# A change to a kernel

A Trainium2 kernel in Tile for eight cores. Each change is traced through the code before it is run; then its result is given, and at the end why.

## The inputs

From the reference program:

~~~python
D_MODEL = 1024
BATCH = 1
SEQ = 256
DEPTH = 2
GRID_W = 64
CTX_LEN = 256
N_Q_HEADS = 8
N_KV_HEADS = 2
HEAD_DIM = 128
ATTN_WIDTH = N_Q_HEADS * HEAD_DIM
KV_WIDTH = N_KV_HEADS * HEAD_DIM
ROPE_AXIS_DIM = HEAD_DIM // 2
ROPE_THETA = 10000.0
Q_BLOCK = 128
SGU_GROUPS = 8
SGU_WIDTH = 512
SGU_CHUNK = 128
FOURIER_GROUPS = 4
FOURIER_WIDTH = 512
N_BRANCHES = 3
FFN_HIDDEN = -(-8 * D_MODEL // (3 * 256)) * 256
Q_END = ATTN_WIDTH
K_END = Q_END + KV_WIDTH
V_END = K_END + KV_WIDTH
SGU_END = V_END + 2 * SGU_WIDTH
FOURIER_END = SGU_END + FOURIER_WIDTH
IN_WIDTH = FOURIER_END + N_BRANCHES * D_MODEL
DEEPNORM_ALPHA = (2 * DEPTH) ** 0.25
DEEPNORM_BETA = (8 * DEPTH) ** -0.25
LN_EPS = 1e-6
RMS_EPS = 1e-6
kernel_name = 'hybrid_gated_attn_gmlp_fourier_dit_block'
_drawn_inputs = setup_float32
def setup_float32(seed: int = 0) -> dict:
    key = jax.random.key(0)
    ks = jax.random.split(key, 24)
    f32 = jnp.float32
    L, D = DEPTH, D_MODEL
    def nrm(k, shape, scale):
        return jax.random.normal(k, shape, f32) * scale
    return {
        'x': nrm(ks[0], (BATCH, SEQ, D), 1.0),
        'c': nrm(ks[1], (BATCH, D), 1.0),
        'ctx': nrm(ks[2], (BATCH, CTX_LEN, D), 1.0),
        'c_ctx': nrm(ks[3], (D,), 1.0),
        'w_ada': nrm(ks[4], (L, D, 6 * D), D ** -0.5),
        'b_ada': nrm(ks[5], (L, 6 * D), 0.01),
        'w_in': nrm(ks[6], (L, D, IN_WIDTH), D ** -0.5),
        'q_gain': 1.0 + nrm(ks[7], (L, HEAD_DIM), 0.02),
        'k_gain': 1.0 + nrm(ks[8], (L, HEAD_DIM), 0.02),
        'sgu_ln_g': 1.0 + nrm(ks[9], (L, SGU_WIDTH), 0.02),
        'sgu_ln_b': nrm(ks[10], (L, SGU_WIDTH), 0.02),
        'w_spatial': nrm(ks[11], (L, SGU_GROUPS, SGU_CHUNK, SGU_CHUNK), SGU_CHUNK ** -0.5),
        'b_spatial': 1.0 + nrm(ks[12], (L, SGU_GROUPS, SGU_CHUNK), 0.02),
        'w_br_attn': nrm(ks[13], (L, ATTN_WIDTH, D), ATTN_WIDTH ** -0.5),
        'w_br_sgu': nrm(ks[14], (L, SGU_WIDTH, D), SGU_WIDTH ** -0.5),
        'w_br_fourier': nrm(ks[15], (L, FOURIER_WIDTH, D), FOURIER_WIDTH ** -0.5),
        'w_out': nrm(ks[16], (L, D, D), D ** -0.5 * DEEPNORM_BETA),
        'ln1_g': 1.0 + nrm(ks[17], (L, D), 0.02),
        'ln1_b': nrm(ks[18], (L, D), 0.02),
        'w_up': nrm(ks[19], (L, D, 2 * FFN_HIDDEN), D ** -0.5),
        'w_down': nrm(ks[20], (L, FFN_HIDDEN, D), FFN_HIDDEN ** -0.5 * DEEPNORM_BETA),
        'ln2_g': 1.0 + nrm(ks[21], (L, D), 0.02),
        'ln2_b': nrm(ks[22], (L, D), 0.02),
    }
def setup_float32(seed=0):
    import zlib
    import numpy as np
    out = dict(_drawn_inputs(seed))
    spreads = {}
    factors = {'ctx': 5.416,
     'b_ada': 5.879,
     'q_gain': 22.561,
     'k_gain': 23.517,
     'sgu_ln_g': 23.731,
     'sgu_ln_b': 25.307,
     'b_spatial': 25.374}
    for name, (base, spread) in spreads.items():
        noise = np.random.default_rng([zlib.crc32(name.encode()), seed]).standard_normal(out[name].shape)
        drawn = base * np.exp(spread * noise) if base else spread * noise
        out[name] = __import__('jax').numpy.asarray(drawn.astype(out[name].dtype))
    for name, factor in factors.items():
        out[name] = (out[name] * factor).astype(out[name].dtype)
    return out
def setup_inputs():
    return {k: jnp.asarray(v).astype(jnp.bfloat16) for k, v in setup_float32(0).items()}
~~~

## The kernel

This version passes the check below. Parts that the changes do not touch are left out, as marked.

~~~python
import math
import ml_dtypes
import numpy as np
import concourse.bass as bass
from concourse import mybir
from concourse.kernels.custom_comms.mesh import tile_mesh_allgather_device, tile_mesh_alltoall_device
G8 = [list(range(8))]
ALL = ("core_a", "core_b", "hbm")
BF = mybir.dt.bfloat16
F32 = mybir.dt.float32
I32 = mybir.dt.int32
ACT = mybir.ActivationFunctionType
OP = mybir.AluOpType
AX = mybir.AxisListType
ALPHA = 4.0 ** 0.25
HID = 352
# ... lines 17 to 32 left out
def _tables():
# ... lines 34 to 42 left out
    rope = cs.reshape(2, 128, 2, 128).transpose(1, 0, 2, 3)
    a = 2 * np.pi * np.outer(np.arange(128), np.arange(128)) / 128
    chan = np.concatenate([np.cos(a), -np.sin(a)], axis=1) / np.sqrt(128.0)
    b = 2 * np.pi * np.outer(t, t) / 256
    tok = np.stack([np.cos(b), np.sin(b)], axis=1) / np.sqrt(256.0)
    tok = tok.reshape(2, 128, 2, 2, 128).transpose(3, 1, 0, 2, 4)
    return rope, chan, tok
class Stream:
    pass
def kernel(tc, ins, outs):
    nc = tc.nc
    out = outs[0]
# ... lines 55 to 68 stand in the diff
        cst = es.enter_context(tc.tile_pool(name="cst", bufs=1))
        wk = es.enter_context(tc.tile_pool(name="wk", bufs=2))
        w1 = es.enter_context(tc.tile_pool(name="w1", bufs=1))
        pz = es.enter_context(tc.tile_pool(name="pz", bufs=1, space=bass.MemoryType.PSUM))
# ... lines 73 to 83 left out
        mm = PE.matmul
        hist = []
        depth = [4]
        def wdma(dst, src):
            d = nc.sync.dma_start(out=dst, in_=src)
            if len(hist) >= depth[0]:
                tc.add_manual_dep(d.ins, hist[-depth[0]].ins.name, mybir.DependencyInfo(mybir.DependencyClass.Sync, mybir.DependencyReason.DATA), reason="pace")
            hist.append(d)
            return d
        def adma(dst, src):
            return nc.scalar.dma_start(out=dst, in_=src)
        def sdma(dst, src):
            return nc.sync.dma_start(out=dst, in_=src)
        def load(shape, src, name, dt=BF, how=wdma, pool=None, tag=None):
            t = (pool or cst).tile(shape, dt, name=name, tag=tag or name)
            how(t[:], src)
            return t
        w_in = ins["w_in"]
        Ws = [Stream(), Stream()]
        def blk(l, dst, off, n, pieces=2):
            src = w_in[l, :, bass.ds(off, n)].rearrange("(k p) f -> p k f", p=128)
# ... lines 105 to 123 left out
        def load_g(l):
            Ws[l].g = []
            for b in range(3):
                t = cst.tile([128, 8, 128], BF, name=f"wg{l}{b}")
                blk(l, t[:], pid * 128 + 3072 + 1024 * b, 128)
                Ws[l].g.append(t)
        def load_br(l):
            W = Ws[l]
            W.brf = load([128, 4, 128], ins["w_br_fourier"][l].rearrange("(k p) f -> p k f", p=128), f"wbrf{l}")
            W.brs = cst.tile([128, 8, 128], BF, name=f"wbrs{l}")
            for h in range(2):
                wdma(W.brs[64 * h:64 * h + 64], ins["w_br_sgu"][l].rearrange("(k p) f -> p k f", p=64))
            W.bra = cst.tile([128, 8, 128], BF, name=f"wbra{l}")
            src = ins["w_br_attn"][l].rearrange("(k p) f -> p k f", p=128)
# ... lines 138 to 140 left out
        def load_up(l):
            W = Ws[l]
            W.up = [cst.tile([128, 8, HID], BF, name=f"wup{l}{h}") for h in range(2)]
# ... lines 144 to 146 left out
        def load_down(l):
            W = Ws[l]
            W.down = cst.tile([128, 3, 1024], BF, name=f"wdown{l}")
            src = ins["w_down"][l, 0:256, :].rearrange("(k p) f -> p k f", p=128)
            wdma(W.down[:, 0, :], src[:, 0])
            wdma(W.down[:, 1, :], src[:, 1])
            wdma(W.down[0:96, 2, :], ins["w_down"][l, 256:352, :])
        def load_ada(l, c0, n, name, **k):
            t = (k.pop("pool", None) or cst).tile([128, n], BF, name=name, tag=k["tag"])
            for i in range(0, n, 1024):
                wdma(t[:, i:i + 1024], ins["w_ada"][l, :, c0 + i:c0 + i + 1024])
            return t
# ... lines 159 to 167 stand in the diff
        sdma(cc[:, 0:1], ins["c"].rearrange("o p -> p o"))
        sdma(cc[:, 1:2], ins["c_ctx"].rearrange("(p o) -> p o", o=1))
        xraw = w1.tile([128, 2, 1024], BF, name="xraw", tag="aallx")
        for n in range(2):
# ... lines 172 to 210 stand in the diff
        MAGIC = float(0x5F3759DF)
        def rsqrt(dst, var, eps, n, tag):
            xe = wk.tile([128, n], F32, name="rs_xe", tag=tag + "xe")
            V.tensor_scalar(out=xe[:], in0=var, scalar1=eps, scalar2=None, op0=OP.add)
            y = wk.tile([128, n], F32, name="rs_y", tag=tag + "y")
            V.tensor_scalar(out=y[:].bitcast(I32), in0=xe[:].bitcast(I32), scalar1=-0.5, scalar2=MAGIC, op0=OP.mult, op1=OP.add)
            t = wk.tile([128, n], F32, name="rs_t", tag=tag + "t")
            for it in range(2):
                V.tensor_tensor(out=t[:], in0=y[:], in1=y[:], op=OP.mult)
                V.scalar_tensor_tensor(out=t[:], in0=t[:], scalar=-0.5, in1=xe[:], op0=OP.mult, op1=OP.mult)
                V.scalar_tensor_tensor(out=dst if it == 1 else y[:], in0=t[:], scalar=1.5, in1=y[:], op0=OP.add, op1=OP.mult)
# ... lines 222 to 228 stand in the diff
        X.raw, C.raw = xraw, craw
        def ln_pre_stats(s):
            st = cst.tile([128, 2, 2, 6], F32, name=f"st{s.n}")
            s.ag = cst.tile([128, 2, 2], F32, name=f"ag{s.n}")
            s.rs = cst.tile([128, 2], F32, name=f"rs0{s.n}")
            for n in range(2):
                for h in range(2):
                    V.bn_stats(out=st[:, n, h, :], in_=s.raw[:, n, 512 * h:512 * h + 512])
            for n in range(2):
                V.bn_aggr(out=s.ag[:, n, :], in_=st[:, n, :, :].rearrange("p a b -> p (a b)"))
            rsqrt(s.rs[:], s.ag[:, :, 1], 1e-6, 2, "r2")
        def ln_pre_stats_act(s):
            s.ag = cst.tile([128, 2, 2], F32, name=f"ag{s.n}")
            s.rs = cst.tile([128, 2], F32, name=f"rs0{s.n}")
            sm = cst.tile([128, 2, 2], F32, name=f"sm0{s.n}")
            jk = w1.tile([128, 1024], BF, name="jk", tag="sndc")
# ... lines 245 to 269 stand in the diff
        def own_state():
            for s in (X, C):
# ... lines 272 to 278 stand in the diff
            V.tensor_copy(dst[:], tp[:])
        mod = [cst.tile([128, 48, 2], F32, name=f"mod{l}") for l in range(2)]
        mpend = []
        def mod_mm(l, wt, b0, b1):
            n = (b1 - b0) * 2
            ps = bank("modps")
            for b in range(b0, b1):
                mm(ps[:, 2 * (b - b0):2 * (b - b0) + 2], lhsT=wt[:, (b - b0) * 128:(b - b0 + 1) * 128], rhs=sil[:], start=True, stop=True)
            snd = w1.tile([128, n], F32, name="mods", tag="mods")
            S.copy(out=snd[:], in_=ps[:, :n])
            rcv = w1.tile([128, 8, n], F32, name="modr", tag="modr")
            tile_mesh_allgather_device(tc, rcv[:], snd[:], "R p f -> S p R f", replica_groups=G8, stream="m")
            mpend.append((l, b0, b1, rcv))
        def mod_fin():
            l, b0, b1, rcv = mpend.pop(0)
            m = mod[l][:, b0:b1, :].rearrange("p b c -> p (b c)")
            V.tensor_reduce(out=m, in_=rcv[:].rearrange("p r f -> p f r"), axis=AX.X, op=OP.add)
            V.tensor_tensor(out=mod[l][:, b0:b1, :], in0=mod[l][:, b0:b1, :],
                            in1=bada[:, l * 48 + b0:l * 48 + b1].unsqueeze(2).to_broadcast([128, b1 - b0, 2]), op=OP.add)
            for v in range(6):
                lo, hi = v * 8, v * 8 + 8
                if lo >= b0 and hi <= b1:
                    if v in (1, 4):
                        V.tensor_scalar(out=mod[l][:, lo:hi, :], in0=mod[l][:, lo:hi, :], scalar1=1.0, scalar2=None, op0=OP.add)
                    elif v in (2, 5):
# ... lines 304 to 328 stand in the diff
            q = L[l]
# ... lines 330 to 363 stand in the diff
                s.zv, s.zk = z[:, :, 0:128], z[:, :, 128:256]
        def sumsq(ss, z, j):
            sq = wk.tile([128, 128], BF, name="sq", tag="sqj")
            for n in range(2):
                S.activation(out=sq[:], in_=z[:, n, :], func=ACT.Square, scale=128.0 ** -0.5, accum_out=ss[:, j, n:n + 1])
        def k_out(s, l, qk, rr):
            q = L[l]
# ... lines 371 to 377 stand in the diff
            S.copy(out=L[l].v[:, 2 * s.i:2 * s.i + 2, :], in_=s.zv)
# ... lines 379 to 385 stand in the diff
            s.rq = w1.tile([128, 2], F32, name="rq", tag="rq" + s.n)
# ... lines 387 to 396 stand in the diff
            t1 = w1.tile([128, 2, 256], F32, name="t1", tag="t1")
            t2 = w1.tile([128, 2, 256], F32, name="t2", tag="t2")
            zin = s.z[:, :, 128:384]
            cg, sg = (t[:].rearrange("p n a d -> p n (a d)") for t in (q.cg, q.sg))
            V.tensor_tensor(out=t1[:], in0=zin, in1=cg, op=OP.mult)
# ... lines 402 to 412 stand in the diff
            rr = w1.tile([128, 2], F32, name="rr1", tag="rr1")
            z = s.zq if a else s.zk
            sumsq(ss, z, 0)
            qk = w1.tile([128, 2, 2, 128], BF, name="qk", tag="qk")
            V.tensor_tensor(out=qk[:, :, a], in0=z, in1=K.gains[l][:, a:a + 1].to_broadcast([128, 2, 128]), op=OP.mult)
            if a:
                q_out(s, qk)
            rsqrt(rr[:], ss[:, 0], 1e-6, 2, "rk")
            if a:
                q_scale(s, rr[:])
# ... lines 423 to 438 stand in the diff
            tile_mesh_allgather_device(tc, s.vall[:].rearrange("p r a b -> p r (a b)"), s.vst[:].rearrange("p a b -> p (a b)"), "R p f -> S p R f", replica_groups=G8, stream=s.n)
        def fourier_a(s, l):
            W = Ws[l]
# ... lines 442 to 448 stand in the diff
            s.fT = wk.tile([128, 256], BF, name="fT", tag="fT")
            S.copy(out=s.fT[:], in_=ps[:, 0:256])
        def fourier_c(s, l):
            fT = s.fT
# ... lines 453 to 471 stand in the diff
            V.tensor_tensor(out=vn[:], in0=vn[:], in1=q.sln[:, 0:1, :].to_broadcast([128, 2, 64]), op=OP.mult)
            vb = w1.tile([128, 2, 64], BF, name="vb", tag="vb")
            V.tensor_tensor(out=vb[:], in0=vn[:], in1=q.sln[:, 1:2, :].to_broadcast([128, 2, 64]), op=OP.add)
            ps = bank("mixps")
            mm(ps[:, 0:128], lhsT=q.wspT[:], rhs=vb[:].rearrange("p n f -> p (n f)"), start=True, stop=True)
# ... lines 477 to 484 stand in the diff
            q = L[l]
            s.k0, s.nk = (0, 512) if s.i == 0 else (256, 256)
            nk = s.nk
            s.sc = zbank("sps")
            for n in range(2):
                mm(s.sc[:, n, 0:nk], lhsT=s.qT[:, 128 * n:128 * n + 128], rhs=q.kT[:, s.k0:s.k0 + nk], start=True, stop=True)
            mx = wk.tile([128, 2], F32, name="mx", tag="mx")
            nb = wk.tile([128, 2], F32, name="nb", tag="nb")
            s.pe = w1.tile([128, 2, 512], BF, name="pexp", tag="pexp")
            s.sm = wk.tile([128, 2], F32, name="sm", tag="sm")
            for n in range(2):
                V.tensor_reduce(out=mx[:, n:n + 1], in_=s.sc[:, n, 0:nk], axis=AX.X, op=OP.max)
                V.scalar_tensor_tensor(out=nb[:, n:n + 1], in0=mx[:, n:n + 1], scalar=-1.0, in1=s.rq[:, n:n + 1], op0=OP.mult, op1=OP.mult)
                S.activation(out=s.pe[:, n, 0:nk], in_=s.sc[:, n, 0:nk], func=ACT.Exp, bias=nb[:, n:n + 1], scale=s.rq[:, n:n + 1], accum_out=s.sm[:, n:n + 1])
        def att_p(s, l):
            q = L[l]
            nk, nt = s.nk, s.nk // 128
            pT = w1.tile([128, 4, 256], BF, name="pT", tag="pT")
# ... lines 503 to 512 stand in the diff
            a = w1.tile([128, 256], BF, name="aT", tag="aT" + s.n)
# ... lines 514 to 526 stand in the diff
            pfa = bank("mf")
            s.pfa = pfa
            for j in range(4):
                mm(pfa[:, 0:256], lhsT=W.brf[:, j, :], rhs=s.gfall[:, 2 * j:2 * j + 2, 128:256], start=(j == 0), stop=(j == 3))
# ... lines 531 to 535 left out
            m2 = wk.tile([128, 256], BF, name="m2", tag="m2")
# ... lines 537 to 541 left out
        def merge_b(s, l):
            W = Ws[l]
# ... lines 544 to 549 left out
        def scatter(s, lhs_tiles, rhs_tiles):
            snd = w1.tile([128, 8, 256], BF, name="snd", tag="snd" + s.n)
            nk = len(lhs_tiles)
            for n in range(2):
                for h in range(2):
                    ps = bank("dps")
# ... lines 556 to 562 left out
            s.rcv = w1.tile([128, 8, 256], BF, name="rcv", tag="rcv" + s.n)
            tile_mesh_alltoall_device(tc, s.rcv[:], snd[:], "R (S i) m f -> S (m i) R f", replica_groups=G8, stream=s.n)
        epsr = cst.tile([128, 2], F32, name="epsr")
        P.memset(epsr[:, 0:1], 0.0)
        P.memset(epsr[:, 1:2], 256e-6)
        def ln_stats(s, y, st):
            c = 4 * s.i
# ... lines 570 to 609 stand in the diff
            l2, v2 = (l, 3) if v == 2 else (l + 1, 0)
            shift, scale = mv(l2, v2, s.i), mv(l2, v2 + 1, s.i)
            tp = tbank("xn_t", [128, 2, 128])
            hh = w1.tile([128, 32, 8], BF, name="hh", tag="hh" + s.n)
# ... lines 614 to 628 stand in the diff
            for i, (o, w) in enumerate(KH):
# ... lines 630 to 636 stand in the diff
                V.tensor_tensor(out=hid[0:w, i, :], in0=ps[0:w, 256:512], in1=t[0:w], op=OP.mult)
            scatter(s, [hid[0:w, i, :] for i, (o, w) in enumerate(KH)], [W.down[0:w, i, :] for i, (o, w) in enumerate(KH)])
        sil = cst.tile([128, 2], BF, name="sil")
        silt = cst.tile([128, 2], F32, name="silt")
# ... lines 641 to 688 stand in the diff
        load_f(1)
        load_g(1)
        load_br(1)
        load_up(1)
        load_down(1)
# ... lines 694 to 700 stand in the diff
        mod_mm(1, ada1a, 0, 16)
        mod_mm(1, ada1b, 16, 48)
        mod_fin()
        mod_fin()
        ln_update(X, 0, 5)
        ffn(C, 0)
        layer_consts(1)
# ... lines 708 to 721 stand in the diff
        c_qk(1, 0)
        att_s(X, 1)
        merge_a(X, 1)
        att_p(X, 1)
        merge_b(X, 1)
        ln_update(X, 1, 2)
        ffn(X, 1)
        fin = ln_update(X, 1, 5, last=True)
# ... lines 730 to 735 left out
~~~

## The check

Each version is built for the chip and then run in the instruction-level simulator with its race detector on. The run must end, and the outputs must be finite and agree with the reference within bounds. A version can fail by a data race, a semaphore race, a deadlock, NaN or inf, wrong values, a read of memory that it has not written, or a refusal by the build. The simulator fills memory that was never written with NaN and refuses most reads of bytes that still belong to an earlier tile. Tile gives a tile its slot at its first write; tiles of one tag take their slots in the order in which the code first writes them, while other ready work may be reordered; a deadlock over slots is found when the kernel is built.

## Change 1, to the kernel above

~~~diff
--- before.py
+++ after.py
@@ -55,14 +55,14 @@
     V, S, P, PE = nc.vector, nc.scalar, nc.gpsimd, nc.tensor
     rope_np, chan_np, tok_np = _tables()
     bf = ml_dtypes.bfloat16
-    rope_d = nc.inline_tensor(np.ascontiguousarray(rope_np).astype(np.float32), name="rope_t")
-    chan_d = nc.inline_tensor(np.ascontiguousarray(chan_np).astype(bf), name="chan_t")
-    tok_d = nc.inline_tensor(np.ascontiguousarray(tok_np).astype(bf), name="tok_t")
-    id_d = nc.inline_tensor(np.eye(128).astype(bf), name="ident_b")
-    idf_d = nc.inline_tensor(np.eye(128).astype(np.float32), name="ident_f")
     j = np.arange(128)
     tokid = (j // 64) * 16 + j % 16
-    blk_d = nc.inline_tensor(np.ascontiguousarray((tokid[:, None] == tokid[None, :]) / 1024.0).astype(np.float32), name="blk_f")
+    blk_np = (tokid[:, None] == tokid[None, :]) / 1024.0
+    f32_np = np.concatenate([rope_np.reshape(128, 512), np.eye(128), blk_np], axis=1)
+    b16_np = np.concatenate([np.eye(128), chan_np], axis=1)
+    f32_d = nc.inline_tensor(np.ascontiguousarray(f32_np).astype(np.float32), name="f32_t")
+    b16_d = nc.inline_tensor(np.ascontiguousarray(b16_np).astype(bf), name="b16_t")
+    tok_d = nc.inline_tensor(np.ascontiguousarray(tok_np).astype(bf), name="tok_t")
     pid = nc.sync.partition_id()
     from contextlib import ExitStack
     with ExitStack() as es:
@@ -159,9 +159,7 @@
         def own_load(i, n):
             t = cst.tile([128, 256], BF, name=f"own{i}")
             src = ins[n][0, bass.ds(pid * 32, 32), :].rearrange("(i n) (q f) -> n q i f", n=2, q=4)
-            for m in range(2):
-                for q in range(4):
-                    sdma(t[64 * m + 16 * q:64 * m + 16 * q + 16, :], src[m, q])
+            sdma(t[:], src)
             return t
         K = Stream()
         cc = cst.tile([128, 2], BF, name="cc")
@@ -172,39 +170,41 @@
             sdma(xraw[:, n], ins["x"][0, 128 * n:128 * n + 128, :])
         ada0a = w1.tile([128, 2048], BF, name="ada0a", tag="rcvx")
         sdma(ada0a[:], ins["w_ada"][0, :, 0:2048])
-        ident = load([128, 128], id_d[:], "ident", how=adma)
+        b16 = load([128, 384], b16_d[:], "b16", how=adma)
+        ident, K.chan = b16[:, 0:128], b16[:, 128:384]
         brow = load([96, 128], ins["b_ada"].rearrange("l (k p) -> (l k) p", p=128), "brow", how=adma)
-        K.rope = load([128, 2, 2, 128], rope_d[:], "rope", F32, how=adma)
-        K.gains, K.sgw = [], []
-        for l in range(2):
-            t = cst.tile([128, 2, 128], BF, name=f"gain{l}")
-            for i, n in enumerate(["k_gain", "q_gain"]):
-                adma(t[:, i, :], ins[n][l:l + 1, :].to_broadcast([128, 128]))
-            K.gains.append(t)
-        for l in range(2):
-            t = cst.tile([128, 2, 64], BF, name=f"sglnrow{l}")
-            for i, n in enumerate(["sgu_ln_g", "sgu_ln_b"]):
-                adma(t[:, i, :], ins[n][l:l + 1, :].to_broadcast([128, 64]))
-            wsp = load([128, 128], ins["w_spatial"][l, 0], f"wsp{l}", how=adma)
-            bsp = load([128, 1], ins["b_spatial"][l].rearrange("o p -> p o"), f"bsp{l}", how=adma)
-            K.sgw.append((t, wsp, bsp))
+        f32t = load([128, 768], f32_d[:], "f32t", F32, how=adma)
+        K.rope = f32t[:, 0:512].rearrange("p (n e d) -> p n e d", n=2, e=2)
+        K.identf, K.blk = f32t[:, 512:640], f32t[:, 640:768]
+        gains = cst.tile([128, 2, 2, 128], BF, name="gains")
+        for i, n in enumerate(["k_gain", "q_gain"]):
+            adma(gains[:, :, i, :], ins[n][:, :].unsqueeze(0).to_broadcast([128, 2, 128]))
+        K.gains = [gains[:, 0], gains[:, 1]]
         craw = cst.tile([128, 2, 1024], BF, name="craw", tag="slot0")
         for n in range(2):
             wdma(craw[:, n], ins["ctx"][0, 128 * n:128 * n + 128, :])
         load_tok(0, "vkqus", 1)
         load_f(0)
-        K.chan = load([128, 256], chan_d[:], "chan", how=sdma)
+        sgln = cst.tile([128, 2, 2, 64], BF, name="sgln")
+        for i, n in enumerate(["sgu_ln_g", "sgu_ln_b"]):
+            sdma(sgln[:, :, i, :], ins[n][:, :].unsqueeze(0).to_broadcast([128, 2, 64]))
+        wsp = load([128, 2, 128], ins["w_spatial"].rearrange("l o p f -> p (l o) f"), "wsp", how=sdma)
+        bsp = cst.tile([128, 2], BF, name="bsp")
+        for l in range(2):
+            sdma(bsp[:, l:l + 1], ins["b_spatial"][l].rearrange("o p -> p o"))
+        K.sgw = [(sgln[:, l], wsp[:, l], bsp[:, l:l + 1]) for l in range(2)]
+        load_g(0)
         K.tokc = cst.tile([128, 2, 2, 128], BF, name="tokc")
         sdma(K.tokc[:], tok_d[bass.ds(pid % 2, 1)].rearrange("o p a b c -> p (o a) b c"))
-        load_g(0)
         ada0b = load_ada(0, 2048, 4096, "ada0b", tag="slot1")
-        K.identf = load([128, 128], idf_d[:], "identf", F32, how=sdma)
-        K.blk = load([128, 128], blk_d[:], "blkm", F32, how=sdma)
-        K.lnrow = cst.tile([64, 128], BF, name="lnrow")
-        for i, n in enumerate(["ln1_g", "ln1_b", "ln2_g", "ln2_b"]):
-            sdma(K.lnrow[16 * i:16 * i + 16], ins[n].rearrange("l (k p) -> (l k) p", p=128))
         depth[0] = 3
         load_br(0)
+        lnr = cst.tile([128, 2, 4, 256], BF, name="lnr")
+        for i, n in enumerate(["ln1_g", "ln1_b", "ln2_g", "ln2_b"]):
+            for l in range(2):
+                src = ins[n][l].rearrange("(q f) -> q f", q=4).unsqueeze(1).to_broadcast([4, 16, 256])
+                for m in range(2):
+                    sdma(lnr[64 * m:64 * m + 64, l, i, :], src)
         K.own = [own_load(0, "x"), own_load(1, "ctx")]
         load_up(0)
         load_down(0)
@@ -222,7 +222,7 @@
         stp = pst.tile([128, 512], F32, name="stp")
         def warm(n):
             for _ in range(n):
-                mm(stp[:, 128:512], lhsT=ident[:], rhs=ident[:].unsqueeze(1).to_broadcast([128, 3, 128]), start=True, stop=True)
+                mm(stp[:, 128:512], lhsT=ident, rhs=ident.unsqueeze(1).to_broadcast([128, 3, 128]), start=True, stop=True)
         X, C = Stream(), Stream()
         X.i, C.i = 0, 1
         X.n, C.n = "x", "c"
@@ -245,25 +245,34 @@
             for n in range(2):
                 S.activation(out=jk[:], in_=s.raw[:, n, :], func=ACT.Identity, scale=1.0 / 1024, accum_out=sm[:, 0, n:n + 1])
                 S.activation(out=jk[:], in_=s.raw[:, n, :], func=ACT.Square, scale=1.0 / 32, accum_out=sm[:, 1, n:n + 1])
-            V.tensor_copy(s.ag[:, :, 0], sm[:, 0, :])
-            V.tensor_tensor(out=s.ag[:, :, 1], in0=sm[:, 0, :], in1=sm[:, 0, :], op=OP.mult)
-            V.tensor_tensor(out=s.ag[:, :, 1], in0=sm[:, 1, :], in1=s.ag[:, :, 1], op=OP.subtract)
-            rsqrt(s.rs[:], s.ag[:, :, 1], 1e-6, 2, "r2")
+            s.sm = sm
+        def ln_pre_pool(s):
+            sm, m2 = s.sm, cst.tile([128, 2], F32, name="m2")
+            mh = cst.tile([128, 2], F32, name="mh")
+            P.memset(mh[:], -0.5)
+            P.tensor_tensor(out=m2[:], in0=sm[:, 0, :], in1=sm[:, 0, :], op=OP.mult)
+            P.tensor_tensor(out=m2[:], in0=sm[:, 1, :], in1=m2[:], op=OP.subtract)
+            P.tensor_scalar(out=m2[:], in0=m2[:], scalar1=1e-6, scalar2=None, op0=OP.add)
+            P.tensor_tensor(out=s.rs[:], in0=m2[:], in1=mh[:], op=OP.pow)
+            s.xn = w1.tile([128, 2, 1024], BF, name="xn", tag="gfall" + s.n)
+            for n in range(2):
+                P.tensor_scalar(out=s.xn[:, n, :], in0=s.raw[:, n, :], scalar1=sm[:, 0, n:n + 1], scalar2=s.rs[:, n:n + 1], op0=OP.subtract, op1=OP.mult)
         def ln_pre_xn(s):
             s.xn = w1.tile([128, 2, 1024], BF, name="xn", tag="gfall" + s.n)
             for n in range(2):
                 V.tensor_scalar(out=s.xn[:, n, :], in0=s.raw[:, n, :], scalar1=s.ag[:, n, 0:1], scalar2=s.rs[:, n:n + 1], op0=OP.subtract, op1=OP.mult)
         def h_first(s):
-            s.h = w1.tile([128, 256, 8], BF, name="h0", tag="hall" + s.n)
+            h0 = w1.tile([128, 2, 256, 4], BF, name="h0", tag="hall" + s.n)
+            s.hk = lambda k, a=0, b=256: h0[:, k // 4, a:b, k % 4]
             for n in range(2):
                 tp = tbank("h_t", [128, 8, 128])
                 for k in range(8):
-                    PE.transpose(tp[:, k, :], s.xn[:, n, k * 128:(k + 1) * 128], ident[:])
-                for k in range(8):
-                    o = s.h[:, 128 * n:128 * n + 128, k]
+                    PE.transpose(tp[:, k, :], s.xn[:, n, k * 128:(k + 1) * 128], ident)
+                for k in (0, 4, 1, 5, 2, 6, 3, 7):
+                    o = h0[:, k // 4, 128 * n:128 * n + 128, k % 4]
                     i = tp[:, k, :]
                     sc, sh = mod[0][:, 8 + k, s.i:s.i + 1], mod[0][:, k, s.i:s.i + 1]
-                    if n:
+                    if k >= 4:
                         S.activation(out=o, in_=i, func=ACT.Identity, bias=sh, scale=sc)
                     else:
                         V.tensor_scalar(out=o, in0=i, scalar1=sc, scalar2=sh, op0=OP.mult, op1=OP.add)
@@ -272,7 +281,6 @@
                 s.x = cst.tile([128, 256], F32, name=f"state{s.n}")
                 S.copy(out=s.x[:], in_=K.own[s.i][:])
         bada = cst.tile([128, 96], F32, name="bada")
-        lnv = cst.tile([128, 64], F32, name="lnv")
         def colvec(dst, rows, n):
             tp = tbank("cv", [128, n])
             PE.transpose(tp[:], rows[:], ident[0:n, 0:n])
@@ -304,25 +312,20 @@
                         V.tensor_scalar(out=mod[l][:, lo:hi, :], in0=mod[l][:, lo:hi, :], scalar1=0.5, scalar2=None, op0=OP.mult)
         def mv(l, v, c):
             return mod[l][:, 8 * v:8 * v + 8, c]
-        def lncol(i, l):
-            return lnv[:, 16 * i + 8 * l:16 * i + 8 * l + 8]
         rows = {}
         def rowvec(key, tag, col):
             e = w1.tile([128, 2, 2, 4, 16], F32, name="rv_e", tag="rv_e")
             for h in range(2):
-                P.tensor_copy(e[:, h], col[:, h::2].unsqueeze(1).unsqueeze(3).to_broadcast([128, 2, 4, 16]))
+                S.copy(out=e[:, h], in_=col[:, h::2].unsqueeze(1).unsqueeze(3).to_broadcast([128, 2, 4, 16]))
             ps = bank("rv_p")
             for h in range(2):
-                PE.transpose(ps[:, 128 * h:128 * h + 128], e[:, h].rearrange("p n q i -> p (n q i)"), K.identf[:])
+                PE.transpose(ps[:, 128 * h:128 * h + 128], e[:, h].rearrange("p n q i -> p (n q i)"), K.identf)
             t = cst.tile([128, 256], F32, name="row" + tag, tag=tag)
             S.copy(out=t[:], in_=ps[:, 0:256])
             rows[key] = t
         def gate_rows(l, v):
             for s in (X, C) if l == 0 else (X,):
                 rowvec((l, s.n, v), f"gr{s.n}{v}", mv(l, v, s.i))
-        def ln_rows(l, which):
-            for i in which:
-                rowvec((l, i), f"lnr{i}", lncol(i, l))
         L = [Stream(), Stream()]
         def layer_consts(l):
             g = K.gains[l]
@@ -330,34 +333,35 @@
             q.cg = cst.tile([128, 2, 2, 128], F32, name=f"cg{l}", tag="cg")
             q.sg = cst.tile([128, 2, 2, 128], F32, name=f"sg{l}", tag="sg")
             for n in range(2):
-                P.tensor_tensor(out=q.cg[:, n], in0=K.rope[:, n, 0:1, :].to_broadcast([128, 2, 128]), in1=g[:], op=OP.mult)
+                P.tensor_tensor(out=q.cg[:, n], in0=K.rope[:, n, 0:1, :].to_broadcast([128, 2, 128]), in1=g, op=OP.mult)
                 for e in range(2):
                     P.tensor_tensor(out=q.sg[:, n, :, e::2], in0=K.rope[:, n, 1:2, e::2].to_broadcast([128, 2, 64]), in1=g[:, :, (1 - e)::2], op=OP.mult)
             t, wsp, bsp = K.sgw[l]
             q.wspT = cst.tile([128, 128], BF, name=f"wspT{l}")
             q.bsp = cst.tile([128, 1], F32, name=f"bspf{l}")
-            P.tensor_scalar(out=q.bsp[:], in0=bsp[:], scalar1=0.5, scalar2=None, op0=OP.mult)
+            P.tensor_scalar(out=q.bsp[:], in0=bsp, scalar1=0.5, scalar2=None, op0=OP.mult)
             q.sln = t
             q.kT = cst.tile([128, 512], BF, name=f"kT{l}")
             q.v = cst.tile([128, 4, 128], BF, name=f"v{l}")
         def wsp_prep(l):
             tp = tbank("wsp_t", [128, 128])
-            PE.transpose(tp[:], K.sgw[l][1][:], ident[:])
+            PE.transpose(tp[:], K.sgw[l][1], ident)
             S.mul(out=L[l].wspT[:], in_=tp[:], mul=0.5)
+        KO = [(0, 4, 1, 5, 2, 6, 3, 7), tuple(range(8))]
         def z_mm(s, l):
             W = Ws[l]
             z = zbank("ztok")
             for n in range(2):
-                for k in range(8):
-                    mm(z[:, n, :], lhsT=s.h[:, 128 * n:128 * n + 128, k], rhs=W.tok[:, k, :], start=(k == 0), stop=(k == 7))
+                for k in KO[l]:
+                    mm(z[:, n, :], lhsT=s.hk(k, 128 * n, 128 * n + 128), rhs=W.tok[:, k, :], start=(k == KO[l][0]), stop=(k == KO[l][7]))
             s.zv, s.zk, s.zq, s.zs = (z[:, :, 128 * i:128 * i + 128] for i in range(4))
             s.z = z
         def z_half(s, l, half):
             W = Ws[l]
             z = bank("zhalf")[:].rearrange("p (n f) -> p n f", n=2)
             for n in range(2):
-                for k in range(8):
-                    mm(z[:, n, :], lhsT=s.h[:, 128 * n:128 * n + 128, k], rhs=W.tok[:, k, 256 * half:256 * half + 256], start=(k == 0), stop=(k == 7))
+                for k in KO[l]:
+                    mm(z[:, n, :], lhsT=s.hk(k, 128 * n, 128 * n + 128), rhs=W.tok[:, k, 256 * half:256 * half + 256], start=(k == KO[l][0]), stop=(k == KO[l][7]))
             if half:
                 s.zq, s.zs = z[:, :, 0:128], z[:, :, 128:256]
             else:
@@ -371,7 +375,7 @@
             tp = tbank("k_t", [128, 2, 128])
             for n in range(2):
                 V.tensor_scalar(out=qk[:, n, 0, :], in0=qk[:, n, 0, :], scalar1=rr[:, n:n + 1], scalar2=None, op0=OP.mult)
-                PE.transpose(tp[:, n, :], qk[:, n, 0, :], ident[:])
+                PE.transpose(tp[:, n, :], qk[:, n, 0, :], ident)
             kc = 256 * s.i
             S.copy(out=q.kT[:, kc:kc + 256], in_=tp[:].rearrange("p n d -> p (n d)"))
         def v_out(s, l):
@@ -379,7 +383,7 @@
         def q_out(s, qk):
             tp = tbank("q_t", [128, 2, 128])
             for n in range(2):
-                PE.transpose(tp[:, n, :], qk[:, n, 1, :], ident[:])
+                PE.transpose(tp[:, n, :], qk[:, n, 1, :], ident)
             s.qT = w1.tile([128, 256], BF, name="qT", tag="qT" + s.n)
             S.copy(out=s.qT[:], in_=tp[:].rearrange("p n d -> p (n d)"))
         def q_scale(s, rr):
@@ -387,10 +391,11 @@
             V.tensor_scalar(out=s.rq[:], in0=rr, scalar1=128.0 ** -0.5, scalar2=None, op0=OP.mult)
         def flat(t):
             return t.rearrange("p a b -> p (a b)")
-        def z_qk(l):
+        def z_qk(l, joint):
             s, q = X, L[l]
-            ss = wk.tile([128, 2, 2], F32, name="ss", tag="ss")
-            rr = w1.tile([128, 2, 2], F32, name="rr", tag="rr")
+            m = 3 if joint else 2
+            ss = wk.tile([128, m, 2], F32, name="ss", tag="ss")
+            rr = w1.tile([128, m, 2], F32, name="rr", tag="rr")
             sumsq(ss, s.zk, 0)
             sumsq(ss, s.zq, 1)
             qk = w1.tile([128, 2, 2, 128], BF, name="qk", tag="qk")
@@ -402,11 +407,22 @@
             for e in range(2):
                 V.tensor_tensor(out=t2[:, :, e::2], in0=zin[:, :, (1 - e)::2], in1=sg[:, :, e::2], op=OP.mult)
             V.tensor_tensor(out=qk[:].rearrange("p n a d -> p n (a d)"), in0=t1[:], in1=t2[:], op=OP.add)
-            rsqrt(flat(rr[:]), flat(ss[:]), 1e-6, 4, "rq")
             q_out(s, qk)
+            if joint:
+                sumsq(ss, C.zk, 2)
+                qkc = w1.tile([128, 2, 1, 128], BF, name="qkc", tag="qkc")
+            sgu_pre_a(s)
+            if joint:
+                V.tensor_tensor(out=qkc[:, :, 0], in0=C.zk, in1=K.gains[l][:, 0:1].to_broadcast([128, 2, 128]), op=OP.mult)
+            rsqrt(flat(rr[:]), flat(ss[:]), 1e-6, 2 * m, f"rq{m}")
             k_out(s, l, qk, rr[:, 0])
+            if joint:
+                k_out(C, l, qkc, rr[:, 2])
             q_scale(s, rr[:, 1])
+            sgu_pre_b(s)
             v_out(s, l)
+            if joint:
+                v_out(C, l)
         def c_qk(l, a):
             s = C
             ss = wk.tile([128, 1, 2], F32, name="ss1", tag="ss1")
@@ -423,16 +439,17 @@
             else:
                 k_out(s, l, qk, rr)
                 v_out(s, l)
-        def sgu_pre(s, l):
+        def sgu_pre_a(s):
             z = s.zs
-            s.vst = w1.tile([128, 2, 6], F32, name="vst", tag="vst" + s.n)
-            a = wk.tile([128, 2, 128], F32, name="ga", tag="ga")
+            a = s.ga = wk.tile([128, 2, 128], F32, name="ga", tag="ga")
             S.activation(out=a[:], in_=z, func=ACT.Square)
             V.tensor_scalar(out=a[:], in0=a[:], scalar1=0.044715, scalar2=1.0, op0=OP.mult, op1=OP.add)
             V.tensor_tensor(out=a[:], in0=z, in1=a[:], op=OP.mult)
             S.activation(out=a[:], in_=a[:], func=ACT.Tanh, scale=math.sqrt(2 / math.pi))
+        def sgu_pre_b(s):
+            s.vst = w1.tile([128, 2, 6], F32, name="vst", tag="vst" + s.n)
             s.uv = w1.tile([128, 2, 128], F32, name="gg", tag=f"gg{s.n}")
-            V.scalar_tensor_tensor(out=s.uv[:], in0=a[:], scalar=1.0, in1=z, op0=OP.add, op1=OP.mult)
+            V.scalar_tensor_tensor(out=s.uv[:], in0=s.ga[:], scalar=1.0, in1=s.zs, op0=OP.add, op1=OP.mult)
             for n in range(2):
                 V.bn_stats(out=s.vst[:, n, :], in_=s.uv[:, n, 64:128])
             s.vall = w1.tile([128, 8, 2, 6], F32, name="vall", tag="vall" + s.n)
@@ -442,7 +459,7 @@
             s.gf = w1.tile([128, 256], BF, name="gf", tag="gf" + s.n)
             ps = bank("fps")
             for k in range(8):
-                mm(ps[:, 0:256], lhsT=W.f[:, k, :], rhs=s.h[:, :, k], start=(k == 0), stop=(k == 7))
+                mm(ps[:, 0:256], lhsT=W.f[:, k, :], rhs=s.hk(k), start=(k == 0), stop=(k == 7))
             s.fps = ps
         def fourier_b(s, l):
             ps = s.fps
@@ -453,19 +470,23 @@
             y = wk.tile([128, 2, 256], BF, name="fy", tag="fy")
             ps2 = bank("fps2")
             for n in range(2):
-                mm(ps2[:, 256 * n:256 * n + 256], lhsT=fT[:, 128 * n:128 * n + 128], rhs=K.chan[:], start=True, stop=True)
+                mm(ps2[:, 256 * n:256 * n + 256], lhsT=fT[:, 128 * n:128 * n + 128], rhs=K.chan, start=True, stop=True)
             S.copy(out=y[:].rearrange("p a b -> p (a b)"), in_=ps2[:])
             ps3 = bank("fps3")
             for i, (n, e) in enumerate([(0, 0), (0, 1), (1, 0), (1, 1)]):
                 mm(ps3[:, 0:128], lhsT=y[:, n, 128 * e:128 * e + 128], rhs=K.tokc[:, n, e, :], start=(i == 0), stop=(i == 3))
             S.copy(out=s.gf[:, 128:256], in_=ps3[:, 0:128])
-        def sgu_post(s, l):
+        def sgu_post_a(s, l):
             q = L[l]
             mvv = wk.tile([128, 2, 2], F32, name="mvv", tag="mvv")
             for n in range(2):
                 V.bn_aggr(out=mvv[:, n, :], in_=s.vall[:, :, n, :])
             rs = wk.tile([128, 2], F32, name="vrs", tag="vrs")
             rsqrt(rs[:], mvv[:, :, 1], 4e-6, 2, "r2")
+            s.mvv, s.vrs = mvv, rs
+        def sgu_post_b(s, l):
+            q = L[l]
+            mvv, rs = s.mvv, s.vrs
             vn = w1.tile([128, 2, 64], F32, name="vn", tag="vn")
             for n in range(2):
                 V.tensor_scalar(out=vn[:, n], in0=s.uv[:, n, 64:128], scalar1=mvv[:, n, 0:1], scalar2=rs[:, n:n + 1], op0=OP.subtract, op1=OP.mult)
@@ -477,8 +498,9 @@
             go = w1.tile([128, 2, 64], BF, name="go", tag="go")
             V.scalar_tensor_tensor(out=go[:], in0=ps[:, 0:128].rearrange("p (n f) -> p n f", n=2), scalar=q.bsp[:], in1=s.uv[:, :, 0:64], op0=OP.add, op1=OP.mult)
             tp = tbank("go_t", [128, 128])
-            PE.transpose(tp[:], go[:].rearrange("p n f -> p (n f)"), ident[:])
+            PE.transpose(tp[:], go[:].rearrange("p n f -> p (n f)"), ident)
             S.copy(out=s.gf[:, 0:128], in_=tp[:])
+        def gf_ag(s):
             s.gfall = w1.tile([128, 8, 256], BF, name="gfall", tag="gfall" + s.n)
             tile_mesh_allgather_device(tc, s.gfall[:], s.gf[:], "R p f -> S p R f", replica_groups=G8, stream=s.n)
         def att_s(s, l):
@@ -503,10 +525,14 @@
             for n in range(2):
                 V.reciprocal(s.sm[:, n:n + 1], s.sm[:, n:n + 1])
                 V.tensor_scalar(out=s.pe[:, n, 0:nk], in0=s.pe[:, n, 0:nk], scalar1=s.sm[:, n:n + 1], scalar2=None, op0=OP.mult)
+            for n in range(2):
                 tp = tbank("p_t", [128, 4, 128])
                 for j in range(nt):
-                    PE.transpose(tp[:, j, :], s.pe[:, n, 128 * j:128 * j + 128], ident[:])
-                (V.tensor_copy if n else S.copy)(out=pT[:, 0:nt, 128 * n:128 * n + 128], in_=tp[:, 0:nt, :])
+                    PE.transpose(tp[:, j, :], s.pe[:, n, 128 * j:128 * j + 128], ident)
+                if n:
+                    V.tensor_copy(pT[:, 0:nt, 128:256], tp[:, 0:nt, :])
+                else:
+                    S.copy(out=pT[:, 0:nt, 0:128], in_=tp[:, 0:nt, :])
             po = bank("ops")
             for j in range(nt):
                 mm(po[:, 0:256], lhsT=q.v[:, s.k0 // 128 + j, :], rhs=pT[:, j, :], start=(j == 0), stop=(j == nt - 1))
@@ -514,13 +540,18 @@
             S.copy(out=a[:], in_=po[:, 0:256])
             s.aall = w1.tile([128, 8, 256], BF, name="aall", tag="aall" + s.n)
             tile_mesh_allgather_device(tc, s.aall[:], a[:], "R p f -> S p R f", replica_groups=G8, stream=s.n)
-        def gates(s, l):
-            W = Ws[l]
+        def gates(s, l, which=(2, 1, 0)):
+            W = Ws[l]
+            if which[0] != 2:
+                return gates_b(s, l, which)
             s.gt = w1.tile([128, 3, 256], BF, name="gt", tag="gt" + s.n)
-            for b in (2, 1, 0):
+            gates_b(s, l, which)
+        def gates_b(s, l, which):
+            W = Ws[l]
+            for b in which:
                 ps = bank("gps")
                 for k in range(8):
-                    mm(ps[:, 0:256], lhsT=W.g[b][:, k, :], rhs=s.h[:, :, k], start=(k == 0), stop=(k == 7))
+                    mm(ps[:, 0:256], lhsT=W.g[b][:, k, :], rhs=s.hk(k), start=(k == 0), stop=(k == 7))
                 S.activation(out=s.gt[:, b, :], in_=ps[:, 0:256], func=ACT.Tanh, scale=0.5)
         def merge_a(s, l):
             W = Ws[l]
@@ -570,40 +601,41 @@
             ps = stp[:, c:c + 2]
             sq = wk.tile([128, 256], F32, name="lnsq", tag="lnsq")
             V.scalar_tensor_tensor(out=sq[:], in0=y, scalar=1.0, in1=y, op0=OP.mult, op1=OP.mult, accum_out=st[:, 1:2])
-            mm(ps, lhsT=K.blk[:], rhs=epsr[:], start=True, stop=False)
-            mm(ps, lhsT=K.blk[:], rhs=st[:], start=False, stop=True)
+            mm(ps, lhsT=K.blk, rhs=epsr[:], start=True, stop=False)
+            mm(ps, lhsT=K.blk, rhs=st[:], start=False, stop=True)
             nv = wk.tile([128, 1], F32, name="nv", tag="nv" + s.n)
             nvh = wk.tile([128, 1], F32, name="nvh", tag="nvh" + s.n)
             yy = wk.tile([128, 1], F32, name="rs_y", tag="rsy" + s.n)
             t = wk.tile([128, 1], F32, name="rs_t", tag="rst" + s.n)
             mu = wk.tile([128, 1], F32, name="mu", tag="mu" + s.n)
             rs = wk.tile([128, 1], F32, name="lrs", tag="lrs" + s.n)
-            V.tensor_copy(mu[:], ps[:, 0:1])
             V.tensor_scalar(out=nv[:], in0=ps[:, 0:1], scalar1=ps[:, 0:1], scalar2=ps[:, 1:2], op0=OP.mult, op1=OP.subtract)
             V.tensor_scalar(out=yy[:].bitcast(I32), in0=nv[:].bitcast(I32), scalar1=-0.5, scalar2=MAGIC - 2.0 ** 30, op0=OP.mult, op1=OP.add)
             V.tensor_scalar(out=nvh[:], in0=nv[:], scalar1=0.5, scalar2=None, op0=OP.mult)
+            V.tensor_copy(mu[:], ps[:, 0:1])
             for it in range(2):
                 V.tensor_scalar(out=t[:], in0=yy[:], scalar1=yy[:], scalar2=nvh[:], op0=OP.mult, op1=OP.mult)
                 V.scalar_tensor_tensor(out=rs[:] if it else yy[:], in0=t[:], scalar=1.5, in1=yy[:], op0=OP.add, op1=OP.mult)
             return mu[:], rs[:]
         def ln_update(s, l, v, last=False):
-            gate, lng, lnb = rows[l, s.n, v], rows[l, v - 2 if v == 2 else 2], rows[l, v - 1 if v == 2 else 3]
+            i = 0 if v == 2 else 2
+            gate, lng, lnb = rows[l, s.n, v], lnr[:, l, i, :], lnr[:, l, i + 1, :]
             sp = bank("sump")
             for r in range(8):
-                mm(sp[:, 0:256], lhsT=ident[:], rhs=s.rcv[:, r, :], start=(r == 0), stop=(r == 7))
+                mm(sp[:, 0:256], lhsT=ident, rhs=s.rcv[:, r, :], start=(r == 0), stop=(r == 7))
             y = w1.tile([128, 256], F32, name="y", tag="y" + s.n)
             t = w1.tile([128, 256], F32, name="yt", tag="yt" + s.n)
             st = wk.tile([128, 2], F32, name="lst", tag="lst" + s.n)
             V.tensor_tensor(out=t[:], in0=sp[:, 0:256], in1=gate[:], op=OP.mult)
             V.scalar_tensor_tensor(out=y[:], in0=s.x[:], scalar=ALPHA, in1=t[:], op0=OP.mult, op1=OP.add, accum_out=st[:, 0:1])
             mu, rs = ln_stats(s, y[:], st)
-            V.scalar_tensor_tensor(out=t[:], in0=y[:], scalar=mu, in1=lng[:], op0=OP.subtract, op1=OP.mult)
+            V.scalar_tensor_tensor(out=t[:], in0=y[:], scalar=mu, in1=lng, op0=OP.subtract, op1=OP.mult)
             if last:
                 fin = w1.tile([128, 256], BF, name="fin", tag="xn2" + s.n)
-                V.scalar_tensor_tensor(out=fin[:], in0=t[:], scalar=rs, in1=lnb[:], op0=OP.mult, op1=OP.add)
+                V.scalar_tensor_tensor(out=fin[:], in0=t[:], scalar=rs, in1=lnb, op0=OP.mult, op1=OP.add)
                 return fin
             st2 = wk.tile([128, 2], F32, name="lst2", tag="lst" + s.n)
-            V.scalar_tensor_tensor(out=s.x[:], in0=t[:], scalar=rs, in1=lnb[:], op0=OP.mult, op1=OP.add, accum_out=st2[:, 0:1])
+            V.scalar_tensor_tensor(out=s.x[:], in0=t[:], scalar=rs, in1=lnb, op0=OP.mult, op1=OP.add, accum_out=st2[:, 0:1])
             mu, rs = ln_stats(s, s.x[:], st2)
             xn = w1.tile([128, 256], BF, name="xn2", tag="xn2" + s.n)
             V.tensor_scalar(out=xn[:], in0=s.x[:], scalar1=mu, scalar2=rs, op0=OP.subtract, op1=OP.mult)
@@ -614,15 +646,16 @@
             hv = hh[:].rearrange("p (i n) (q h) -> p h n q i", n=2, h=2)
             hm = w1.tile([128, 2, 2, 4, 16], F32, name="hm", tag="yt" + s.n)
             for h in range(2):
-                PE.transpose(tp[:, h, :], xn[:, 128 * h:128 * h + 128], ident[:])
+                PE.transpose(tp[:, h, :], xn[:, 128 * h:128 * h + 128], ident)
             for h in range(2):
                 sc = scale[:, h::2].unsqueeze(1).unsqueeze(3).to_broadcast([128, 2, 4, 16])
                 V.tensor_tensor(out=hm[:, h], in0=tp[:, h, :].rearrange("p (n q i) -> p n q i", n=2, q=4), in1=sc, op=OP.mult)
             for h in range(2):
                 sh = shift[:, h::2].unsqueeze(1).unsqueeze(3).to_broadcast([128, 2, 4, 16])
                 V.tensor_tensor(out=hv[:, h], in0=hm[:, h], in1=sh, op=OP.add)
-            s.h = w1.tile([128, 256, 8], BF, name="hall", tag="hall" + s.n)
-            tile_mesh_allgather_device(tc, s.h[:].rearrange("p (r t) k -> p r (t k)", r=8), hh[:].rearrange("p t k -> p (t k)"), "R p f -> S p R f", replica_groups=G8, stream=s.n)
+            hall = w1.tile([128, 256, 8], BF, name="hall", tag="hall" + s.n)
+            s.hk = lambda k, a=0, b=256: hall[:, a:b, k]
+            tile_mesh_allgather_device(tc, hall[:].rearrange("p (r t) k -> p r (t k)", r=8), hh[:].rearrange("p t k -> p (t k)"), "R p f -> S p R f", replica_groups=G8, stream=s.n)
         def ffn(s, l):
             W = Ws[l]
             hid = w1.tile([128, 3, 256], BF, name="hid", tag="hid" + s.n)
@@ -630,7 +663,7 @@
                 ps = bank("ups")
                 for h in range(2):
                     for k in range(8):
-                        mm(ps[0:w, 256 * h:256 * h + 256], lhsT=W.up[h][:, k, o:o + w], rhs=s.h[:, :, k], start=(k == 0), stop=(k == 7))
+                        mm(ps[0:w, 256 * h:256 * h + 256], lhsT=W.up[h][:, k, o:o + w], rhs=s.hk(k), start=(k == 0), stop=(k == 7))
                 t = wk.tile([128, 256], F32, name="ft", tag="ft")
                 S.activation(out=t[0:w], in_=ps[0:w, 0:256], func=ACT.Tanh, scale=0.5)
                 V.scalar_tensor_tensor(out=t[0:w], in0=t[0:w], scalar=1.0, in1=ps[0:w, 0:256], op0=OP.add, op1=OP.mult)
@@ -641,48 +674,51 @@
         S.activation(out=silt[:], in_=cc[:], func=ACT.Tanh, scale=0.5)
         V.tensor_scalar(out=silt[:], in0=silt[:], scalar1=0.5, scalar2=0.5, op0=OP.mult, op1=OP.add)
         V.tensor_tensor(out=sil[:], in0=silt[:], in1=cc[:], op=OP.mult)
+        warm(14)
         colvec(bada, brow, 96)
-        warm(8)
         ln_pre_stats(X)
         ln_pre_xn(X)
         mod_mm(0, ada0a, 0, 16)
+        warm(12)
+        ln_pre_stats_act(C)
         layer_consts(0)
-        ln_pre_stats_act(C)
-        ln_pre_xn(C)
+        ln_pre_pool(C)
         mod_fin()
         h_first(X)
         z_mm(X, 0)
         h_first(C)
         z_half(C, 0, 0)
         fourier_a(X, 0)
-        z_qk(0)
-        sgu_pre(X, 0)
-        c_qk(0, 0)
+        z_qk(0, True)
+        fourier_b(X, 0)
         att_s(X, 0)
-        fourier_b(X, 0)
+        sgu_post_a(X, 0)
+        gates(X, 0, (2, 1))
+        att_p(X, 0)
+        sgu_post_b(X, 0)
         fourier_c(X, 0)
         wsp_prep(0)
-        att_p(X, 0)
+        gf_ag(X)
+        gates(X, 0, (0,))
         z_half(C, 0, 1)
-        sgu_post(X, 0)
-        gates(X, 0)
         mod_mm(0, ada0b, 16, 48)
         c_qk(0, 1)
-        sgu_pre(C, 0)
+        sgu_pre_a(C)
+        sgu_pre_b(C)
         fourier_a(C, 0)
         fourier_b(C, 0)
         fourier_c(C, 0)
-        colvec(lnv, K.lnrow, 64)
         own_state()
         merge_a(X, 0)
         merge_b(X, 0)
         mod_fin()
-        ln_rows(0, (0, 1))
         gate_rows(0, 2)
         att_s(C, 0)
+        sgu_post_a(C, 0)
         gates(C, 0)
-        sgu_post(C, 0)
         att_p(C, 0)
+        sgu_post_b(C, 0)
+        gf_ag(C)
         ada1a = load_ada(1, 0, 2048, "ada1a", tag="slot0")
         ada1b = load_ada(1, 2048, 4096, "ada1b", tag="slot1")
         load_tok(1, "vkqus")
@@ -694,7 +730,6 @@
         ln_update(X, 0, 2)
         merge_a(C, 0)
         merge_b(C, 0)
-        ln_rows(0, (2, 3))
         gate_rows(0, 5)
         ffn(X, 0)
         ln_update(C, 0, 2)
@@ -708,14 +743,14 @@
         wsp_prep(1)
         z_mm(X, 1)
         fourier_a(X, 1)
-        z_qk(1)
-        sgu_pre(X, 1)
+        z_qk(1, False)
         fourier_b(X, 1)
         fourier_c(X, 1)
+        gates(X, 1)
+        sgu_post_a(X, 1)
+        sgu_post_b(X, 1)
+        gf_ag(X)
         ln_update(C, 0, 5)
-        gates(X, 1)
-        sgu_post(X, 1)
-        ln_rows(1, range(4))
         gate_rows(1, 2)
         gate_rows(1, 5)
         z_half(C, 1, 0)
~~~

### Trace

1. The hunks in order:
   - Constants: `rope_d`, `chan_d`, `id_d`, `idf_d`, `blk_d` become `f32_d` [128, 768] and `b16_d` [128, 384].
   - `own_load`: eight DMAs become one.
   - Loads: `b16`, `f32t`, `gains` [128,2,2,128], `sgln`, `wsp`, `bsp`; `load_g(0)` moves up; `lnr` [128,2,4,256] replaces `lnrow`.
   - `warm`: `ident` is now a view.
   - `ln_pre_pool`: statistics of C on GpSimd; tiles `m2`, `mh`, and `xn` under tag `gfallc`.
   - `h_first`: layout [128,2,256,4], accessor `s.hk`, engine chosen by `k`.
   - `lnv`, `lncol`, `ln_rows` go; `rowvec` copies on ScalarE.
   - `layer_consts`, `wsp_prep`, `z_mm`, `z_half`: views and the order `KO`.
   - `z_qk(l, joint)`: C's keys join X's; tile `qkc`, tags `rq2`/`rq3`.
   - `sgu_pre`, `sgu_post` split into `_a`/`_b`; `gf_ag` separate; `att_p` loop split; `gates` takes `which`.
   - `ln_stats`, `ln_update`: reordered copy, `lnr` views, `hall`.
   - The call order at the bottom changes for layers 0 and 1.

2. Packed constants. `rope_np` is [128,2,2,128], so `reshape(128, 512)` matches `"p (n e d) -> p n e d"` with n=2, e=2, d=128. The columns are 0:512 rope, 512:640 identity, 640:768 `blk_np`, total 768. `b16_np` is 128 + 256 = 384. All views agree with their new uses, including `ident[0:n, 0:n]` with n=96. Closed.

3. Are the merged loads right in index? Destination partition in `own_load` was 64m+16q+i; the source order `n q i f` enumerates the same 2·4·16 = 128 rows. The rows are right, but the source is [2,4,16,256] against [128,256]. The `lnr` source [4,16,256] against a [64,256] slice is the same kind. Element counts match (32768 and 16384). Whether the builder wants equal shapes is not shown; this stays unproved either way. The value placed at partition 64m+16q+i, column f, is feature 256q+f. The removed `rowvec` path gave 256q+128h+p, the same feature. `gains[:, :, i, :]` is [128,2,128], as its broadcast is. `wsp` from `"l o p f -> p (l o) f"` is [128,2,128] with o=1, supported by the old `[l, 0]` load and a [128,1] `bsp`.

4. `ln_pre_pool`: is every input written? `sm` gets all four columns from the two `accum_out` activations for n=0,1, in `ln_pre_stats_act(C)`, called earlier. `mh` is memset. `m2` = E[x²] − mean² + 1e-6, then `OP.pow` with −0.5 gives the reciprocal root. All operands are SBUF, so the Trainium skill's ban on GpSimd touching PSUM is met. The skill does not say whether pow is legal there. `s.ag` for C is no longer written, but its only reader, `ln_pre_xn`, is called only for X. `xn` is 4096 bytes per partition, like `gfall` of that tag, and its readers in `h_first(C)` precede `gf_ag(C)`. Closed apart from pow.

5. `h_first`: VectorE takes k=0..3 and ScalarE k=4..7 of one PSUM tile `tp`, one bank of 8·128·2 = 2048 bytes. The Trainium skill's PSUM page says that two engines reading one bank and quadrant collide. Tile orders same-bank accesses of two engines within a tensor, so this costs time only. Writes cover k//4 in 0,1 and k%4 in 0..3, for n=0 and n=1: all 8·256 elements. `h0` and `hall` are locals of their calls, so each lambda keeps its own tile. `KO[0]` starts at 0 and stops at 7, each k once; `KO[1]` is natural order. Closed.

6. Joint `z_qk`: `C.zk` and `C.zv` come from `z_half(C, 0, 0)`, called before. `ss` is [128,3,2], with rows 0, 1, 2 written by three `sumsq` calls before `rsqrt` over 6 columns. `k_out(C, l, qkc, rr[:, 2])` uses `qk[:, n, 0, :]`, valid with a middle size of 1. `kT` columns 0:256 and 256:512 and `v` slices 0:2 and 2:4 are therefore written before `att_s(X, 0)`, which reads 512 keys. Between the halves of `sgu_pre` only one `wk` tile of tag `ga` is live per stream. Closed.

7. `gates` split: for layer 0 X, `(2, 1)` allocates `gt`; `(0,)` goes to `gates_b` on the same tile. All three branches precede `merge_a(X, 0)`. `fourier_b` reads `s.fps` from `fourier_a`, and `fourier_c` follows `fourier_b`. `gf_ag(X)` follows both writers of `s.gf`, `sgu_post_b` (columns 0:128) and `fourier_c` (128:256). Closed.

8. `sgu_post_b`: who writes each operand before the call? `mvv` and `rs` come from `sgu_post_a`, whose `vall` was gathered in `sgu_pre_b`. `q.sln` and `q.bsp` come from loads and `layer_consts(0)`. The matrix operand is `mm(ps[:, 0:128], lhsT=q.wspT[:], ...)`. `layer_consts` only creates `q.wspT = cst.tile([128, 128], BF, name=f"wspT{l}")`. The printed writer is `S.mul(out=L[l].wspT[:], in_=tp[:], mul=0.5)` inside `wsp_prep`.

9. Does `wsp_prep(0)` still come first? Old order: `fourier_c(X, 0)`, `wsp_prep(0)`, `att_p(X, 0)`, `z_half(C, 0, 1)`, `sgu_post(X, 0)`; the write preceded the read. New order: `att_p(X, 0)`, `sgu_post_b(X, 0)`, `fourier_c(X, 0)`, `wsp_prep(0)`, `gf_ag(X)`. The matmul on `wspT0` is now traced before its only write. Tile derives dependencies from traced order, so the later write becomes a write after this read; no edge can make the matmul wait for it. No earlier tile or loop trip supplies the bytes, since `wspT0` is a tile of its own in `cst` and the layers are unrolled. The read is of memory with no writer, and the tile has not even received its slot by a first write.

10. Is another instance affected? `sgu_post_b(C, 0)` comes after `wsp_prep(0)`. In layer 1, `wsp_prep(1)` precedes `z_mm(X, 1)` and thus `sgu_post_b(X, 1)`. Only the first X call is wrong.

11. Remaining places. `ln_stats` moves the `mu` copy two instructions later, with `ps` unchanged. `lnr` views are legal VectorE inputs. `rowvec` on ScalarE writes the same `e`. The SBUF growth is small: `lnr` 4096 replaces four 1024-byte rows, and `qkc` at 512 replaces `lnrow` and `lnv` at 256 each. Closed.

12. Ranking: the read of `wspT0` before any write is certain on every schedule. The reshaped DMA sources and pow are only unproved. The forecast is that the first `sgu_post_b(X, 0)` matmul is caught as a read of unwritten memory, whether on tracing the tile or in the simulator; if it were let through, NaN would be the consequence.

Verdict before the run: it reads memory that it has not written, or goes out of bounds (chance of passing: 3 in 100).

### Result

The version read memory that it had not written, or went out of bounds.

~~~text
concourse.bass_interp.WorkerFailure: Worker process crashed during simulation: 4 (exit code 1), 5 (exit code 1), 6 (exit code 1), 7 (exit code 1)
Worker 4 raised RuntimeError: Attempt to read data for sbuf tensor wspT0_320 (id: 54) accessed memory that's uninitialized
(The other workers' errors are in this exception's `raised`, and on stderr.)
~~~

## Trying a fix

Steps 8 and 9 of the trace already found this: the message's sbuf tensor wspT0_320 is the tile `wspT0`, which the `mixps` matmul of `sgu_post_b(X, 0)` reads before `wsp_prep(0)` writes it. Worker 4's line names it. The call of `wsp_prep(0)` has to precede that one.

~~~diff
--- before.py
+++ after.py
@@ -696,7 +696,7 @@
         gates(X, 0, (2, 1))
         att_p(X, 0)
+        wsp_prep(0)
         sgu_post_b(X, 0)
         fourier_c(X, 0)
-        wsp_prep(0)
         gf_ag(X)
         gates(X, 0, (0,))
~~~

With the transpose and `S.mul` traced first, the matmul of `sgu_post_b(X, 0)` waits for a full write of `wspT0`; `wsp` is loaded and `layer_consts(0)` has made the tile. No tile or byte is added, and only the order of two PSUM users changes. The build got as far as simulation, so the reshaped DMA sources and pow were accepted. What remains is a race or wrong values in code that the early stop may have hidden. Chance of passing: 84 in 100.

The patched version passed the check.

The pass confirms that the patch cures the fault: the matmul now has an earlier writer to wait for. It was not run on a chip. "only the order of two PSUM users changes" is false: `wsp_t` now precedes `mixps`, `go_t`, `fps2` and `fps3`. The patch gives up only the late place of `wsp_prep(0)`. No other printed call needs mending; layer 1 already prepares first.

## Why change 1 failed

A version fails by a read of memory that it has not written, as the check's text says, and Tile derives dependencies from traced order, so a write traced later waits for the read and not the reverse. Before the change, `wsp_prep(0)` stood ahead of `att_p(X, 0)` and `sgu_post(X, 0)`, which protected the matmul.

A chip would be harmed too (not run): the matmul would take whatever SBUF holds there as its stationary operand, giving wrong SGU values for X in layer 0.

The trace in hindsight. The forecast was right. Steps 8, 9 and 10 decided it, and they hold: they find the writer, its new place and the one call affected.

Step 12 left open where the read would be caught; the message settles it: the simulator, not the build.

Step 11 is false in a count: it says that `ln_stats` moves the `mu` copy two instructions later, but the diff moves it past three, those that write `nv`, `yy` and `nvh`. The verdict does not rest on it.

Step 3's doubt about shapes and step 4's about pow were left open. The patched version's pass settles that the check takes the reshaped DMA sources, such as [2,4,16,256] against [128,256], and GpSimd `pow`, and that it finds no other fault in the new call order.

To carry over. When a change reorders the calls of a Python-unrolled kernel or splits a function, list for each tile made once and written in a separate preparation call which call writes it, and check that this call precedes the first reader in the new order.
